# A change to a kernel

A Trainium2 kernel in Tile for eight cores. Each change is traced through the code before it is run; then its result is given, and at the end why.

## The inputs

From the reference program:

~~~python
D_MODEL = 1024
BATCH = 1
SEQ = 256
DEPTH = 2
CHUNK = 64
WINDOW = 128
WIN_CHUNKS = WINDOW // CHUNK
WIN_KEYS = WIN_CHUNKS * CHUNK
ATTN_WIDTH = D_MODEL // 2
POOL_WIDTH = D_MODEL - ATTN_WIDTH
HEAD_DIM = 64
N_Q_HEADS = ATTN_WIDTH // HEAD_DIM
N_KV_HEADS = 2
Q_PER_KV = N_Q_HEADS // N_KV_HEADS
KV_WIDTH = N_KV_HEADS * HEAD_DIM
POOL_WINDOWS = (2, 4, 8, 16)
N_POOL_GROUPS = len(POOL_WINDOWS)
POOL_GROUP_WIDTH = POOL_WIDTH // N_POOL_GROUPS
IN_WIDTH = ATTN_WIDTH + 2 * KV_WIDTH + POOL_WIDTH
D_FF = 2816
N_EXPERTS = 8
TOP_K = 2
N_DENSE = (DEPTH + 1) // 2
N_MOE = DEPTH // 2
RMS_EPS = 1e-6
kernel_name = "hybrid_swa_sink_pool_moe_sandwich"
_drawn_inputs = setup_float32
def setup_float32(seed: int = 0) -> dict:
    key = jax.random.key(0)
    ks = jax.random.split(key, 20)
    f = jnp.float32
    def nrm(k, shape, fan_in):
        return jax.random.normal(k, shape, f) * (fan_in ** -0.5)
    def gain(k, shape):
        return 1.0 + 0.1 * jax.random.normal(k, shape, f)
    return {
        "x": jax.random.normal(ks[0], (BATCH, SEQ, D_MODEL), f),
        "pre_mix_gain": gain(ks[1], (DEPTH, D_MODEL)),
        "w_in": nrm(ks[2], (DEPTH, D_MODEL, IN_WIDTH), D_MODEL),
        "attn_sinks": jax.random.normal(ks[3], (DEPTH, N_Q_HEADS), f),
        "pool_w": nrm(ks[4], (DEPTH, N_POOL_GROUPS, POOL_GROUP_WIDTH, POOL_GROUP_WIDTH), POOL_GROUP_WIDTH),
        "pool_scale": gain(ks[5], (DEPTH, POOL_WIDTH)),
        "attn_out_gain": gain(ks[6], (DEPTH, ATTN_WIDTH)),
        "pool_out_gain": gain(ks[7], (DEPTH, POOL_WIDTH)),
        "w_out": nrm(ks[8], (DEPTH, D_MODEL, D_MODEL), D_MODEL),
        "post_mix_gain": gain(ks[9], (DEPTH, D_MODEL)),
        "pre_ffn_gain": gain(ks[10], (DEPTH, D_MODEL)),
        "post_ffn_gain": gain(ks[11], (DEPTH, D_MODEL)),
        "dense_w_gate": nrm(ks[12], (N_DENSE, D_MODEL, D_FF), D_MODEL),
        "dense_w_up": nrm(ks[13], (N_DENSE, D_MODEL, D_FF), D_MODEL),
        "dense_w_down": nrm(ks[14], (N_DENSE, D_FF, D_MODEL), D_FF),
        "moe_router": nrm(ks[15], (N_MOE, D_MODEL, N_EXPERTS), D_MODEL),
        "moe_w_gate": nrm(ks[16], (N_MOE, N_EXPERTS, D_MODEL, D_FF), D_MODEL),
        "moe_w_up": nrm(ks[17], (N_MOE, N_EXPERTS, D_MODEL, D_FF), D_MODEL),
        "moe_w_down": nrm(ks[18], (N_MOE, N_EXPERTS, D_FF, D_MODEL), D_FF),
    }
def setup_float32(seed=0):
    import zlib
    import numpy as np
    out = dict(_drawn_inputs(seed))
    spreads = {}
    factors = {}
    for name, (base, spread) in spreads.items():
        noise = np.random.default_rng([zlib.crc32(name.encode()), seed]).standard_normal(out[name].shape)
        drawn = base * np.exp(spread * noise) if base else spread * noise
        out[name] = __import__('jax').numpy.asarray(drawn.astype(out[name].dtype))
    for name, factor in factors.items():
        out[name] = (out[name] * factor).astype(out[name].dtype)
    return out
def setup_inputs():
    return {k: jnp.asarray(v).astype(jnp.bfloat16) for k, v in setup_float32(0).items()}
~~~

## The kernel

This version passes the check below. Parts that the changes do not touch are left out, as marked.

~~~python
import ml_dtypes
import numpy as np
from concourse import bass, mybir
BF = mybir.dt.bfloat16
F16 = mybir.dt.float16
F32 = mybir.dt.float32
ACT = mybir.ActivationFunctionType
ALU = mybir.AluOpType
AX = mybir.AxisListType
C8 = ("core_a", "core_b", "hbm")
G8 = [list(range(8))]
EPS = 1e-6
CAP = 128
# ... lines 14 to 27 left out
def _tables():
    p = np.arange(128)
    bias = np.full((8, 128, 512), -1e30, np.float32)
    for h in range(8):
        slope = 2.0 ** -(h + 1)
        for a, off in ((0, 0), (1, 256)):
            nk = 128 if a == 0 else 256
            t = a * 128 + p[:, None]
            s = np.arange(nk)[None, :]
            n = t // 64
            ok = (s // 64 == n) | (s // 64 == n - 1)
            bias[h, :, off : off + nk] = np.where(ok, -slope * np.abs(t - s), -1e30)
    pt = np.zeros((8, 128, 384), np.float32)
    for c in range(8):
        w = (2, 4, 8, 16)[c // 2]
        t = np.arange(256)
        cnt = np.minimum(t + 1, w)
        m = ((t[None, :] - t[:, None] >= 0) & (t[None, :] - t[:, None] < w)) / cnt[None, :]
# ... lines 46 to 74 stand in the diff
            return ps.tile([128, cols], dt, name=name, tag=f"b{k}")
        nc.scalar.preload_act_table_set("natural_log_exp_and_others")
        zt = sb.tile([128, 512], BF, name="zt")
        nc.vector.memset(zt[:], 0.0)
        epst = sb.tile([128, 1], F32, name="epst")
        nc.vector.memset(epst[:], EPS)
        def after(dma, ins):
# ... lines 82 to 94 stand in the diff
        nc.gpsimd.dma_start(out=gr[8:24, 0:64], in_=ins["attn_out_gain"].rearrange("l (r p) -> (l r) p", p=64))
        nc.gpsimd.dma_start(out=gr[8:24, 64:128], in_=ins["pool_out_gain"].rearrange("l (r p) -> (l r) p", p=64))
        def load_win(l):
            w = sb.tile([128, 8, 320], BF, name=f"win{l}", tag="win", bufs=2)
# ... lines 99 to 104 left out
        def load_wout(l):
            w = sb.tile([128, 8, 1024], BF, name=f"wout{l}", tag="wout")
            wout.append(w)
            src = ins["w_out"][l].rearrange("(b r p) f -> b p r f", b=2, p=64)
            def part(q0, q1):
# ... lines 110 to 114 left out
            return part
        win, wout, wout_rest = [], [], []
        load_win(0)()
        bias = sb.tile([128, 2, 256], BF, name="bias")
        nc.sync.dma_start(out=bias[:].rearrange("p a k -> p (a k)"), in_=tb_bias[bass.ds(pid, 1)].rearrange("o p f -> p (o f)"))
        pt = sb.tile([128, 384], F16, name="pt")
# ... lines 121 to 128 stand in the diff
        wr = sb.tile([128, 8, 8], BF, name="wr")
        gL = {}
        with nc.allow_non_contiguous_dma(reason="small"):
            nc.gpsimd.dma_start(out=snk[:], in_=ins["attn_sinks"].rearrange("l o -> o l").broadcast_to([128, 2]))
# ... lines 133 to 139 stand in the diff
                out=g[:], in_=ins[key][l].rearrange("(j c) -> j c", j=4).unsqueeze(1).broadcast_to([4, 32, 256])
            )
            gL[key, l] = g
        load_gain("post_mix_gain", 0)
        load_gain("pre_ffn_gain", 0)
        def late_loads():
# ... lines 146 to 150 left out
            with nc.allow_non_contiguous_dma(reason="small"):
                nc.gpsimd.dma_start(out=wr[:], in_=ins["moe_router"][0].rearrange("(k p) e -> p k e", p=128))
        wout0_part = load_wout(0)
        wout0_part(0, 3)
        dg = sb.tile([128, 8, 352], BF, name="dg", tag="dgu", bufs=2)
        du = sb.tile([128, 8, 352], BF, name="du", tag="dgu", bufs=2)
        dd = sb.tile([128, 3, 1024], BF, name="dd", tag="dd")
        def load_dense(ins_after):
            after(wout0_part(3, 4), ins_after)
            nc.sync.dma_start(out=dg[:], in_=ins["dense_w_gate"][0].rearrange("(k p) f -> p k f", p=128))
            nc.sync.dma_start(out=du[:], in_=ins["dense_w_up"][0].rearrange("(k p) f -> p k f", p=128))
        CH = [(0, 6), (6, 12), (12, 17), (17, 22)]
        wg = sb.tile([128, 8, FF], BF, name="wg")
        wu = sb.tile([128, 8, FF], BF, name="wu")
        WD = [(0, 3, "wdp", 1), (3, 2, "dgu", 2), (5, 2, "dgu", 2), (7, 3, "dd", 1), (10, 2, "win", 2), (12, 2, "win", 2), (14, 8, "wout", 1)]
        wd, wtiles = {}, {}
        def moe_pieces():
# ... lines 168 to 170 left out
            for b, e in CH:
                f = slice(b * 128, e * 128)
# ... lines 173 to 175 left out
            for b, n, tag, nb in WD:
                w = sb.tile([128, n, 1024], BF, name=f"wd{b}", tag=tag, bufs=nb)
# ... lines 178 to 185 stand in the diff
                        yield nc.sync.dma_start(out=wtiles[b][:, i:e, f], in_=sd[:, b + i : b + e, f])
        pieces = moe_pieces()
        def prefetch(n, ins_after):
            for i in range(n):
                d = next(pieces, None)
                if d is not None and i == 0 and ins_after is not None:
                    after(d, ins_after)
# ... lines 193 to 195 left out
        def t(shape, dt, tag):
            n_id[0] += 1
            return sb.tile(shape, dt, name=f"{tag}_{n_id[0]}", tag=tag)
        def bcast(dst, src, tag, **kw):
            with tc.collective(replica_groups=G8, shared_outs=[dst], sems=1) as cc:
                (r,) = cc.sems
                inc = cc.remote_dma_broadcast_einops(dst, src, remote_sem=r, **kw)
                cc.wait_inc(r, inc, acquire=[dst])
# ... lines 204 to 209 left out
        def keep_warm(n, k):
            pw = bank(k, f"pw{n_id[0]}_{k}")
            n_id[0] += 1
            for _ in range(n):
                nc.tensor.matmul(pw[:], lhsT=zt[:, 0:128], rhs=zt[:], start=True, stop=True)
        def sum_sq(x, st, c):
            sq = t([128, 256], BF, "junk")
            nc.scalar.activation(sq[:], x, ACT.Square, accum_out=st[:, c : c + 1])
        def new_stats():
            return t([128, 4], F32, "stats")
        def post_and_pre(x_old, st, f, key, l, key2, l2):
            v = t([128, 256], F32, "v")
            nc.vector.tensor_tensor(v[:], f, gL[key, l][:], op=ALU.mult)
            sum_sq(f, st, 0)
            j2 = t([128, 256], BF, "junk2")
            nc.vector.scalar_tensor_tensor(j2[:], v[:], 2.0, x_old, op0=ALU.mult, op1=ALU.mult, accum_out=st[:, 1:2])
            sum_sq(v[:], st, 2)
            pss = bank(7, f"pss{n_id[0]}")
            nc.tensor.matmul(pss[:, 0:4], lhsT=c32[:, 0:128], rhs=st[:], start=True, stop=True)
            keep_warm(8, 3)
# ... lines 230 to 232 left out
            nc.vector.scalar_tensor_tensor(sc[:, 1:2], sc[:, 2:3], r[:, 0:1], sc[:, 1:2], op0=ALU.mult, op1=ALU.add)
            nc.vector.scalar_tensor_tensor(sc[:, 3:4], sc[:, 1:2], r[:, 0:1], sc[:, 3:4], op0=ALU.mult, op1=ALU.add)
            xn = t([128, 256], F32, f"x{key}{l}")
            nc.vector.scalar_tensor_tensor(xn[:], v[:], r[:, 0:1], x_old, op0=ALU.mult, op1=ALU.add)
            r2 = inv_sqrt(sc[:, 3:4], 1.0 / 1024, [128, 1], "rstd2")
# ... lines 238 to 265 stand in the diff
            nc.tensor.matmul(ps_s[:], lhsT=ident, rhs=bias[:].rearrange("p a k -> p (a k)"), start=True, stop=False)
            pvu = [bank(2 + a, f"pvu{l}{a}") for a in range(2)]
            proj_vu(pvu[0], w, 0)
            qT = t([64, 256], F16, "qT")
            kT = t([64, 256], F16, "kT")
            nc.scalar.activation(qT[:], pq[0:64, 0:256], ACT.Copy, scale=0.125)
            nc.vector.tensor_copy(kT[:], pk[64:128, 0:256])
# ... lines 273 to 275 left out
            vu = t([128, 2, 192], F16, "vu")
            nm = t([128, 2], F32, "nm")
            nc.vector.reduce_max(nm[:], s2, axis=AX.X, negate=True)
            nc.scalar.copy(vu[:, 0], pvu[0][:, 0:192])
            e = t([128, 2, 256], F16, "e")
            den = t([128, 2], F32, "den")
            ri = t([128, 2], F32, "ri")
            pr = t([128, 2, 256], F16, "pr")
            for a in range(2):
                nk = 129 if a == 0 else 256
                nc.scalar.activation(e[:, a, 0:nk], s2[:, a, 0:nk], ACT.Exp, bias=nm[:, a : a + 1], accum_out=den[:, a : a + 1])
            nc.vector.tensor_copy(vu[:, 1], pvu[1][:, 0:192])
            for a in range(2):
                nc.vector.reciprocal(ri[:, a : a + 1], den[:, a : a + 1])
                nk = 128 * (a + 1)
                nc.vector.tensor_scalar(pr[:, a, 0:nk], e[:, a, 0:nk], ri[:, a : a + 1], None, op0=ALU.mult)
# ... lines 292 to 295 left out
            pT = t([128, 384], F16, "pT")
# ... lines 297 to 314 left out
            sent = nc.vector.tensor_copy(yv[0:64], pya[0:64, 0:256])
# ... lines 316 to 320 left out
            yr = t([128, 8, 32], F16, "yr")
            bcast(yr[:], y[:], f"y{l}", rearrange="R p S f -> S p R f")
            if l == 0:
                late_loads()
            sq = t([128, 8, 32], BF, "ysq")
            nc.scalar.activation(sq[:], yr[:], ACT.Square)
            pss = bank(7, f"pyss{l}")
            for r in range(8):
                nc.tensor.matmul(pss[:, 0:32], lhsT=cb[:, 0:128], rhs=sq[:, r, :], start=(r == 0), stop=(r == 7))
            keep_warm(4, 3)
            ygd = t([128, 8, 32], F32, "ygd")
            nc.vector.tensor_tensor(ygd[:], yr[:], yg_of(l).unsqueeze(2).broadcast_to([128, 8, 32]), op=ALU.mult)
            rs = inv_sqrt(pss[:, 0:32], 1.0 / 512, [128, 32], "yrs")
            yn = t([128, 8, 32], F16, "yn")
            nc.vector.tensor_tensor(yn[:], ygd[:], rs[:].unsqueeze(1).broadcast_to([128, 8, 32]), op=ALU.mult)
            po = bank(1, f"po{l}")
            for r in range(8):
                for j in range(4):
                    nc.tensor.matmul(
# ... lines 340 to 343 left out
                        stop=(r == 7),
                        tile_position=(0, j * 32),
# ... lines 346 to 385 stand in the diff
        rs0 = inv_sqrt(ssum[:], 1.0 / 1024, [128, 2], "rs0")
        keep_warm(9, 6)
        pgr = bank(7, "pgr")
        nc.tensor.matmul(pgr[:, 0:24], lhsT=gr[:], rhs=ident[0:24, 0:24], start=True, stop=True)
        nc.vector.tensor_copy(gpy[:], pgr[:, 0:24])
        keep_warm(4, 6)
        dr = sb.tile([128, 2, 128], F16, name="dr")
        for a in range(2):
            nc.vector.tensor_scalar(dr[:, a], ident, rs0[:, a : a + 1], None, op0=ALU.mult)
        for a in range(2):
            for b in range(2):
                pt0 = bank(a * 2 + b, f"pt0{a}{b}")
                for k in range(4):
                    nc.tensor.matmul(
                        pt0[:, k * 128 : (k + 1) * 128],
                        lhsT=x0[:, a, (b * 4 + k) * 128 : (b * 4 + k + 1) * 128],
# ... lines 402 to 406 left out
                if nv:
                    nc.vector.tensor_tensor(
                        hT0[:, b * 4 : b * 4 + nv, a * 128 : (a + 1) * 128],
                        pt0[:, 0 : nv * 128].rearrange("p (k f) -> p k f", k=nv),
                        gpy[:, b * 4 : b * 4 + nv].unsqueeze(2).broadcast_to([128, nv, 128]),
                        op=ALU.mult,
                    )
                if b == 1:
                    for k in range(nv, 4):
                        nc.scalar.activation(
                            hT0[:, 4 + k, a * 128 : (a + 1) * 128],
# ... lines 418 to 421 left out
        def proj_vu0(pvu, w, a):
            for k in range(8):
                nc.tensor.matmul(
                    pvu[:, 0:192], lhsT=hT0[:, k, a * 128 : (a + 1) * 128], rhs=w[:, k, 128:320], start=(k == 0), stop=(k == 7)
                )
        st = new_stats()
        x1, h = mix(0, lambda k: hT0[:, k, :], proj_vu0, xo_b[:], st, "pre_ffn_gain", 0)
        def after_hf(i):
            after(nc.sync.dma_start(out=dd[:, 0:2], in_=ins["dense_w_down"][0, 0:256].rearrange("(k p) f -> p k f", p=128)), i)
            nc.sync.dma_start(out=dd[0:96, 2], in_=ins["dense_w_down"][0, 256:352])
# ... lines 432 to 512 stand in the diff
            for j in range(4):
                inc += cc.remote_dma_broadcast_einops(
                    hall[:, :, j * 256 : (j + 1) * 256],
                    h[j * 32 : (j + 1) * 32, :],
                    remote_sem=r,
                    repeat="R (a i) c -> S (R i) a c",
                    sizes={"a": 2},
                )
            cc.wait_inc(r, inc, acquire=[hall[:]])
# ... lines 522 to 534 stand in the diff
        nc.scalar.activation(ex[:], lg[:], ACT.Exp, bias=nmx[:])
        nc.scalar.preload_act_table_set("silu_and_others")
        gm = sb.tile([32, 8], F32, name="gm")
        dn = sb.tile([32, 1], F32, name="dn")
        nc.vector.scalar_tensor_tensor(gm[:], lg[:], mx[:, 1:2], ex[:], op0=ALU.is_ge, op1=ALU.mult, accum_out=dn[:])
# ... lines 540 to 595 stand in the diff
            for z, ww in ((0, wg), (1, wu)):
                for q in range(2):
                    o = (gi * 2 + q) * 128
                    for k in range(8):
                        nc.tensor.matmul(
                            pgu[:, (z * 2 + q) * CAP : (z * 2 + q + 1) * CAP],
                            lhsT=ww[:, k, o : o + 128],
                            rhs=hg[:, k],
# ... lines 604 to 609 stand in the diff
            nc.vector.scalar_tensor_tensor(
                act[:, gi * 2 : gi * 2 + 2].rearrange("p m c -> p (m c)"), th[:], ASC, pgu[:, n : 2 * n], op0=ALU.mult, op1=ALU.mult
            )
        n_slots = nc.values_load(
            cnt[0:1, 0:1], min_val=0, max_val=256, skip_runtime_bounds_check_because="a count over 256 tokens"
# ... lines 615 to 630 stand in the diff
                        nc.tensor.matmul(
                            pg[:, 0:128],
                            lhsT=hall[:, a, bass.ds(i * 128, 128)],
                            rhs=sel2[:, a],
                            start=(a == 0),
                            stop=(a == 1),
                        )
# ... lines 638 to 644 stand in the diff
                    nc.tensor.transpose(psT2[:, a * 128 : (a + 1) * 128], sel2[:, a], ident)
# ... lines 646 to 652 stand in the diff
                                pgu2[:, z * 128 : (z + 1) * 128],
                                lhsT=ww[:, k, bass.ds(i * 128, 128)],
                                rhs=hg2[:, k],
# ... lines 656 to 659 left out
                    nc.scalar.activation(sg2[:], pgu2[:, 0:128], ACT.Silu)
                    nc.vector.scalar_tensor_tensor(
                        act2[:, bass.ds(i, 1)].rearrange("p o c -> p (o c)"), sg2[:], ASC, pgu2[:, 128:256], op0=ALU.mult, op1=ALU.mult
                    )
                py2 = [bank(4 + hf, f"py2{hf}") for hf in range(2)]
                for hf in range(2):
                    nc.tensor.matmul(py2[hf][:], lhsT=zt[:, 0:128], rhs=zt[:], start=True, stop=False)
                for w0, wn, *_ in WD:
                    with tc.For_i(0, wn) as i:
                        for hf in range(2):
                            nc.tensor.matmul(
                                py2[hf][:],
                                lhsT=act2[:, bass.ds(i + w0, 1)].rearrange("p o c -> p (o c)"),
                                rhs=wtiles[w0][:, bass.ds(i, 1), hf * 512 : (hf + 1) * 512].rearrange("p o f -> p (o f)"),
# ... lines 674 to 710 stand in the diff
        nc.vector.tensor_tensor(v[:], f, gL["post_ffn_gain", 1][:], op=ALU.mult)
        pss = bank(7, "pssz")
        nc.tensor.matmul(pss[:, 0:1], lhsT=c32[:, 0:128], rhs=st[:, 0:1], start=True, stop=True)
# ... lines 714 to 720 stand in the diff
                incs[j // 2] += cc.remote_dma_broadcast_einops(
                    ob[j // 2][:, :, (j % 2) * 256 : (j % 2 + 1) * 256],
                    x4[j * 32 : (j + 1) * 32, :],
                    remote_sem=cc.sems[j // 2],
                    repeat="R (a i) c -> S (R i) a c",
                    sizes={"a": 2},
                )
            for hf in range(2):
                cc.wait_inc(cc.sems[hf], incs[hf], acquire=[ob[hf][:]])
        ov = out[0].rearrange("(r a i) d -> a r i d", r=8, a=2)
        for hf in range(2):
            nc.sync.dma_start(out=ov[0][:, :, hf * 512 : (hf + 1) * 512], in_=ob[hf][:, 0])
            nc.scalar.dma_start(out=ov[1][:, :, hf * 512 : (hf + 1) * 512], in_=ob[hf][:, 1])
~~~

## The check

Each version is built for the chip and then run in the instruction-level simulator with its race detector on. The run must end, and the outputs must be finite and agree with the reference within bounds. A version can fail by a data race, a semaphore race, a deadlock, NaN or inf, wrong values, a read of memory that it has not written, or a refusal by the build. The simulator fills memory that was never written with NaN and refuses most reads of bytes that still belong to an earlier tile. Tile gives a tile its slot at its first write; tiles of one tag take their slots in the order in which the code first writes them, while other ready work may be reordered; a deadlock over slots is found when the kernel is built. The race detector takes semaphore waits and drains, with what follows from them, as order. Queue order serves between TensorE's matmuls and transposes, except in the row-tile case below; on another engine it does not order a compute instruction's write after an earlier compute instruction's read, whatever the distance. It also counts as data races, when nothing orders them, two engines on one PSUM bank and 32-partition quadrant, reads included; two matmuls from different row tiles of one tiling mode into one bank and quadrant; and two Pool instructions in which different Q7 cores both read or both write the same 16 partitions, the cores being counted from each operand's start partition. A wait on an engine's compute instruction covers its earlier compute instructions. Most reads of SBUF or PSUM bytes last written under another tensor's name are refused, padding included.

## Change 1, to the kernel above

~~~diff
--- before.py
+++ after.py
@@ -46,29 +46,27 @@
         m = m - np.eye(256)
         pt[c, :, 0:256] = m[0:128, :]
         pt[c, :, 256:384] = m[128:256, 128:256]
-    c16 = np.zeros((128, 128 + 64), np.float32)
+    c16 = np.zeros((128, 128 + 64 + 128), np.float32)
     c16[:, 0:128] = np.eye(128)
     for a in range(2):
         for i in range(16):
             c16[p % 16 == i, 128 + a * 32 + a * 16 + i] = 1.0 / ASC
-    cb = np.zeros((128, 384), np.float32)
+    c16[:, 192:] = np.arange(128)[None, :] - 512
+    cb = np.zeros((128, 512), np.float32)
     cb[:, 0:128] = (p[:, None] // 64) == (p[None, :] // 64)
-    cb[:, 128:256] = p[:, None] < p[None, :]
+    cb[:, 128:256] = (p[:, None] < p[None, :]) - 512.0 * np.eye(128)
     cb[:, 256:384] = 1.0
-    c32 = np.zeros((128, 256), np.float32)
-    c32[:, 0:128] = (p[:, None] % 32) == (p[None, :] % 32)
-    c32[:, 128:] = np.arange(128)[None, :]
+    cb[:, 384:] = (p[:, None] % 32) == (p[None, :] % 32)
     return (
         bias.astype(ml_dtypes.bfloat16),
         pt.astype(np.float16),
         c16.astype(np.float16),
         cb.astype(ml_dtypes.bfloat16),
-        c32,
     )
 def kernel(tc, ins, outs):
     nc = tc.nc
     out = outs[0]
-    tb_bias, tb_pt, tb_16, tb_b, tb_32 = [nc.inline_tensor(t, name=f"tab{i}") for i, t in enumerate(_tables())]
+    tb_bias, tb_pt, tb_16, tb_b = [nc.inline_tensor(t, name=f"tab{i}") for i, t in enumerate(_tables())]
     pid = nc.sync.partition_id()
     with tc.sbuf_pool(name="sb", bufs=1) as sb, tc.psum_pool(name="ps", bufs=1) as ps, tc.manual_schedule():
         def bank(k, name, dt=F32, cols=512):
@@ -82,13 +80,14 @@
             tc.add_manual_dep(
                 dma.ins, ins.ins.name, mybir.DependencyInfo(mybir.DependencyClass.Sync, mybir.DependencyReason.DATA), reason="pacing"
             )
-        x0 = sb.tile([128, 2, 1024], BF, name="x0", tag="big", bufs=3)
+        x0 = sb.tile([128, 2, 1024], BF, name="x0", tag="big", bufs=2)
         xsrc = ins["x"][0].rearrange("(a p) d -> p a d", p=128)
         nc.sync.dma_start(out=x0[:, 0], in_=xsrc[:, 0])
         nc.scalar.dma_start(out=x0[:, 1], in_=xsrc[:, 1])
-        c16 = sb.tile([128, 192], F16, name="c16")
+        c16 = sb.tile([128, 320], F16, name="c16")
         nc.scalar.dma_start(out=c16[:], in_=tb_16[:, :])
         ident = c16[:, 0:128]
+        iota = c16[:, 192:320]
         gr = sb.tile([24, 128], BF, name="gr")
         gpy = sb.tile([128, 24], F32, name="gpy")
         nc.scalar.dma_start(out=gr[0:8], in_=ins["pre_mix_gain"][0].rearrange("(k p) -> k p", p=128))
@@ -121,8 +120,8 @@
         nc.sync.dma_start(out=pt[:], in_=tb_pt[bass.ds(pid, 1)].rearrange("o p f -> p (o f)"))
         xo_b = sb.tile([128, 256], BF, name="xo_b")
         nc.sync.dma_start(out=xo_b[:], in_=ins["x"][0, bass.ds(pid * 32, 32)].rearrange("t (j c) -> j t c", j=4))
-        c32 = sb.tile([128, 256], F32, name="c32")
-        cb = sb.tile([128, 384], BF, name="cb")
+        c32 = sb.tile([128, 128], F32, name="c32")
+        cb = sb.tile([128, 512], BF, name="cb")
         poolw = sb.tile([128, 2, 64], BF, name="poolw")
         psc = sb.tile([128, 2], F32, name="psc")
         snk = sb.tile([128, 2], F32, name="snk")
@@ -133,7 +132,7 @@
             nc.gpsimd.dma_start(out=psc[64:128], in_=ins["pool_scale"].rearrange("l p -> p l"))
             nc.sync.dma_start(out=poolw[:], in_=ins["pool_w"].rearrange("l o p f -> p l (o f)"))
             nc.sync.dma_start(out=cb[:], in_=tb_b[:, :])
-            nc.sync.dma_start(out=c32[:], in_=tb_32[:, :])
+            nc.gpsimd.tensor_copy(c32[:], cb[:, 384:512])
         def load_gain(key, l):
             g = sb.tile([128, 256], BF, name=f"g_{key}{l}")
             nc.gpsimd.dma_start(
@@ -178,8 +177,8 @@
                 wtiles[b] = w
                 for i in range(n):
                     wd[b + i] = w[:, i]
-            for hf in range(2):
-                f = slice(hf * 512, (hf + 1) * 512)
+            for c0, cn in RANGES:
+                f = slice(c0, c0 + cn)
                 for b, n, *_ in WD:
                     for i in range(0, n, 4):
                         e = min(n, i + 4)
@@ -238,28 +237,37 @@
             h = t([128, 256], F16, f"h{key2}{l2}")
             nc.vector.scalar_tensor_tensor(h[:], xn[:], r2[:, 0:1], gL[key2, l2][:], op0=ALU.mult, op1=ALU.mult)
             return xn, h
-        def own_T(h, tag, on_sent):
-            pT = bank(6, f"pT{tag}", F16, 256)
+        def send_T(h, tag, on_sent):
+            hT = t([128, 2, 128], F16, f"hTo{tag}")
+            pT = [bank(6 + c2, f"pT{tag}{c2}", F16, 128) for c2 in range(2)]
             for c2 in range(2):
-                nc.tensor.transpose(pT[:, c2 * 128 : (c2 + 1) * 128], h[:, c2 * 128 : (c2 + 1) * 128], ident)
-            keep_warm(8 if tag != "e" else 1, 3)
-            hT = t([128, 256], F16, f"hTo{tag}")
-            on_sent(nc.vector.tensor_copy(hT[:], pT[:, 0:256]))
-            return hT
-        def gather_T(hT, tag):
-            hA = sb.tile([128, 8, 256], F16, name=f"hA{tag}", tag="big", bufs=3)
-            bcast(hA[:], hT[:], tag, repeat="R p f -> S p R f")
+                nc.tensor.transpose(pT[c2][:, 0:128], h[:, c2 * 128 : (c2 + 1) * 128], ident)
+            nc.vector.tensor_copy(hT[:, 0], pT[0][:, 0:128])
+            on_sent(nc.scalar.copy(hT[:, 1], pT[1][:, 0:128]))
+            if tag == "e":
+                keep_warm(1, 3)
+                return hT
+            keep_warm(7, 3)
+            hA = [sb.tile([128, 8, 128], F16, name=f"hA{tag}{c2}", tag="bigh", bufs=6) for c2 in range(2)]
+            with tc.collective(replica_groups=G8, shared_outs=[hA[0][:], hA[1][:]], sems=2) as cc:
+                incs = [
+                    cc.remote_dma_broadcast_einops(hA[c2][:], hT[:, c2], remote_sem=cc.sems[c2], repeat="R p f -> S p R f")
+                    for c2 in range(2)
+                ]
+                for c2 in range(2):
+                    cc.wait_inc(cc.sems[c2], incs[c2], acquire=[hA[c2][:]])
             return hA
+        KS = (0, 2, 4, 6, 1, 3, 5, 7)
         def mix(l, rhs, proj_vu, x_old, st, key2, l2):
             w = win[l]
             ps_s = bank(4, f"s{l}")
             s2 = ps_s[:].rearrange("p (a k) -> p a k", a=2)
             pq = bank(0, f"pq{l}")
             pk = bank(1, f"pk{l}")
-            for k in range(8):
-                nc.tensor.matmul(pq[0:64, 0:256], lhsT=w[:, k, 0:64], rhs=rhs(k), start=(k == 0), stop=(k == 7))
+            for k in KS:
+                nc.tensor.matmul(pq[0:64, 0:256], lhsT=w[:, k, 0:64], rhs=rhs(k), start=(k == KS[0]), stop=(k == KS[-1]))
                 nc.tensor.matmul(
-                    pk[64:128, 0:256], lhsT=w[:, k, 64:128], rhs=rhs(k), start=(k == 0), stop=(k == 7), tile_position=(0, 64)
+                    pk[64:128, 0:256], lhsT=w[:, k, 64:128], rhs=rhs(k), start=(k == KS[0]), stop=(k == KS[-1]), tile_position=(0, 64)
                 )
             nc.vector.tensor_copy(bias[:, 0, 128:129], snk[:, l : l + 1])
             nc.vector.tensor_copy(bias[:, 1, 0:1], snk[:, l : l + 1])
@@ -346,40 +354,40 @@
                     )
             keep_warm(5, 3)
             return post_and_pre(x_old, st, po[:, 0:256], "post_mix_gain", l, key2, l2)
-        def exchange_sum(emit_half, tag):
-            rv = [sb.tile([128, 2, 512], F16, name=f"rv{tag}{hf}", tag="bigh", bufs=4) for hf in range(2)]
-            pf = bank(6, f"pf{tag}")
-            with tc.collective(replica_groups=G8, shared_outs=[rv[0][:], rv[1][:]], sems=2) as cc:
+        RANGES = ((0, 512), (512, 256), (768, 256))
+        def exchange_sum(emit, tag, pf):
+            rv = [sb.tile([128, 2, n], F16, name=f"rv{tag}{q}", tag="bigh", bufs=6) for q, (_, n) in enumerate(RANGES)]
+            with tc.collective(replica_groups=G8, shared_outs=[r[:] for r in rv], sems=3) as cc:
                 incs = []
-                for hf in range(2):
-                    part = emit_half(hf)
+                for q in range(3):
+                    part = emit(q)
                     incs.append(
                         cc.remote_dma_broadcast_einops(
-                            rv[hf][:], part[:], remote_sem=cc.sems[hf], rearrange="R (S i) a f -> S (R i) a f"
+                            rv[q][:], part[:], remote_sem=cc.sems[q], rearrange="R (S i) a f -> S (R i) a f"
                         )
                     )
-                for hf in range(2):
-                    cc.wait_inc(cc.sems[hf], incs[hf], acquire=[rv[hf][:]])
-            for hf in range(2):
+                for q in range(3):
+                    cc.wait_inc(cc.sems[q], incs[q], acquire=[rv[q][:]])
+            for q, (c0, n) in enumerate(RANGES):
                 for a in range(2):
-                    for j in range(2):
-                        jj = hf * 2 + j
+                    for j in range(n // 256):
+                        jj = c0 // 256 + j
                         nc.tensor.matmul(
                             pf[jj * 32 : (jj + 1) * 32, 0:256],
                             lhsT=c16[:, 128 + a * 32 : 160 + a * 32],
-                            rhs=rv[hf][:, a, j * 256 : (j + 1) * 256],
+                            rhs=rv[q][:, a, j * 256 : (j + 1) * 256],
                             start=(a == 0),
                             stop=(a == 1),
                             tile_position=(0, jj * 32),
                         )
             return pf[:, 0:256]
         ss0 = sb.tile([128, 2, 2], F32, name="ss0")
-        h0 = sb.tile([128, 2, 1024], F16, name="h0", tag="big", bufs=3)
-        hT0 = sb.tile([128, 8, 256], F16, name="hT0", tag="big", bufs=3)
+        hT0 = sb.tile([128, 8, 256], F16, name="hT0", tag="big", bufs=2)
         for a in range(2):
-            nc.scalar.activation(h0[:, a, 0:512], x0[:, a, 0:512], ACT.Square, accum_out=ss0[:, a, 0:1])
+            h0 = sb.tile([128, 2, 512], BF, name=f"h0{a}", tag="bigh", bufs=6)
+            nc.scalar.activation(h0[:, 0], x0[:, a, 0:512], ACT.Square, accum_out=ss0[:, a, 0:1])
             nc.vector.scalar_tensor_tensor(
-                h0[:, a, 512:1024], x0[:, a, 512:1024], 1.0, x0[:, a, 512:1024], op0=ALU.mult, op1=ALU.mult, accum_out=ss0[:, a, 1:2]
+                h0[:, 1], x0[:, a, 512:1024], 1.0, x0[:, a, 512:1024], op0=ALU.mult, op1=ALU.mult, accum_out=ss0[:, a, 1:2]
             )
         ssum = sb.tile([128, 2], F32, name="ssum")
         nc.vector.tensor_tensor(ssum[:], ss0[:, :, 0], ss0[:, :, 1], op=ALU.add)
@@ -432,81 +440,86 @@
             load_win(1)()
             wout_rest.append(load_wout(1))
             wout_rest[0](0, 2)
-        hF = gather_T(own_T(h, "f0", after_hf), "f0")
+        hF = send_T(h, "f0", after_hf)
         st = new_stats()
         sum_sq(x1[:], st, 3)
         def nat(hA, k):
             j, c2 = k // 2, k % 2
-            return hA[:, :, c2 * 128 + j * 32 : c2 * 128 + (j + 1) * 32]
+            return hA[c2][:, :, j * 32 : (j + 1) * 32]
         nc.scalar.preload_act_table_set("silu_and_others")
         actT = sb.tile([128, 3, 256], F16, name="dact")
+        pgu = [bank(3 + m, f"pgu{m}") for m in range(3)]
+        def dense_gu(m, z, ks):
+            n = 128 if m < 2 else 96
+            for k in ks:
+                nc.tensor.matmul(
+                    pgu[m][0:n, z * 256 : (z + 1) * 256],
+                    lhsT=(dg, du)[z][:, k, m * 128 : m * 128 + n],
+                    rhs=nat(hF, k),
+                    start=(k == KS[0]),
+                    stop=(k == KS[-1]),
+                )
+        for m in range(3):
+            dense_gu(m, 0, KS[0:4])
         for m in range(3):
             n = 128 if m < 2 else 96
-            pgu = bank(3 + m, f"pgu{m}")
-            for wi, ww in enumerate((dg, du)):
-                for k in range(8):
-                    nc.tensor.matmul(
-                        pgu[0:n, wi * 256 : (wi + 1) * 256],
-                        lhsT=ww[:, k, m * 128 : m * 128 + n],
-                        rhs=nat(hF, k),
-                        start=(k == 0),
-                        stop=(k == 7),
-                    )
+            dense_gu(m, 0, KS[4:8])
+            dense_gu(m, 1, KS)
             th = t([128, 256], F32, "th")
-            nc.scalar.activation(th[0:n], pgu[0:n, 0:256], ACT.Silu)
+            nc.scalar.activation(th[0:n], pgu[m][0:n, 0:256], ACT.Silu)
             for a in range(2):
                 nc.vector.scalar_tensor_tensor(
                     actT[0:n, m, a * 128 : (a + 1) * 128].rearrange("p (r i) -> p r i", r=8),
                     th[0:n].rearrange("p (r b i) -> p b r i", r=8, b=2)[:, a],
                     ASC,
-                    pgu[0:n, 256:512].rearrange("p (r b i) -> p b r i", r=8, b=2)[:, a],
+                    pgu[m][0:n, 256:512].rearrange("p (r b i) -> p b r i", r=8, b=2)[:, a],
                     op0=ALU.mult,
                     op1=ALU.mult,
                 )
-        def dense_half(hf):
-            part = sb.tile([128, 2, 512], F16, name=f"part0{hf}", tag="bigh", bufs=4)
-            for a in range(2):
-                pd = bank((0, 1, 6, 7)[a * 2 + hf], f"pd{a}{hf}")
-                for m in range(3):
-                    n = 128 if m < 2 else 96
-                    nc.tensor.matmul(
-                        pd[:],
-                        lhsT=actT[0:n, m, a * 128 : (a + 1) * 128],
-                        rhs=dd[0:n, m, hf * 512 : (hf + 1) * 512],
-                        start=(m == 0),
-                        stop=(m == 2),
-                    )
-                if a:
-                    sent = nc.scalar.copy(part[:, a], pd[:])
-                else:
-                    nc.vector.tensor_copy(part[:, a], pd[:])
-            if hf:
+        def dense_part(q):
+            c0, cn = RANGES[q]
+            part = sb.tile([128, 2, cn], F16, name=f"part0{q}", tag="bigh", bufs=6)
+            pd = [bank((0, 6, 0)[q] + a, f"pd{a}{q}") for a in range(2)]
+            for ms in ((0, 1), (2,)):
+                for a in range(2):
+                    for m in ms:
+                        n = 128 if m < 2 else 96
+                        nc.tensor.matmul(
+                            pd[a][:, 0:cn],
+                            lhsT=actT[0:n, m, a * 128 : (a + 1) * 128],
+                            rhs=dd[0:n, m, c0 : c0 + cn],
+                            start=(m == 0),
+                            stop=(m == 2),
+                        )
+            nc.vector.tensor_copy(part[:, 0], pd[0][:, 0:cn])
+            sent = nc.scalar.copy(part[:, 1], pd[1][:, 0:cn])
+            if q == 2:
                 nc.scalar.preload_act_table_set("natural_log_exp_and_others")
                 after(wout_rest[0](2, 4), sent)
                 prefetch(1, None)
                 keep_warm(5, 3)
             return part
-        f = exchange_sum(dense_half, "0")
+        f = exchange_sum(dense_part, "0", bank(2, "pf0"))
         keep_warm(4, 3)
         x2, h = post_and_pre(x1[:], st, f, "post_ffn_gain", 0, "pre_mix_gain", 1)
-        hM = gather_T(own_T(h, "m1", lambda i: prefetch(6, i)), "m1")
+        hM = send_T(h, "m1", lambda i: prefetch(6, i))
         st = new_stats()
         sum_sq(x2[:], st, 3)
         def proj_vu1(pvu, w, a):
-            for k in range(8):
-                o = (k % 2) * 128 + (k // 2) * 32
+            for k in KS:
+                j, c2 = k // 2, k % 2
                 for r in range(4):
                     nc.tensor.matmul(
                         pvu[r * 32 : (r + 1) * 32, 0:192],
-                        lhsT=hM[:, a * 4 + r, o : o + 32],
+                        lhsT=hM[c2][:, a * 4 + r, j * 32 : (j + 1) * 32],
                         rhs=w[:, k, 128:320],
-                        start=(k == 0),
-                        stop=(k == 7),
+                        start=(k == KS[0]),
+                        stop=(k == KS[-1]),
                         tile_position=(0, r * 32),
                     )
         x3, h = mix(1, lambda k: nat(hM, k), proj_vu1, x2[:], st, "pre_ffn_gain", 1)
-        hTo = own_T(h, "e", lambda i: prefetch(1, i))
-        hall = sb.tile([128, 2, 1024], F16, name="hall", tag="big", bufs=3)
+        hTo = send_T(h, "e", lambda i: prefetch(1, i))
+        hall = sb.tile([128, 2, 1024], F16, name="hall", tag="big", bufs=2)
         with tc.collective(replica_groups=G8, shared_outs=[hall[:]], sems=1) as cc:
             (r,) = cc.sems
             inc = 0
@@ -522,13 +535,14 @@
         pl = bank(7, "pl")
         for k in range(8):
             j, c2 = k // 2, k % 2
-            o = c2 * 128 + j * 32
-            nc.tensor.matmul(pl[0:32, 0:8], lhsT=hTo[:, o : o + 32], rhs=wr[:, k, :], start=(k == 0), stop=(k == 7))
+            nc.tensor.matmul(pl[0:32, 0:8], lhsT=hTo[:, c2, j * 32 : (j + 1) * 32], rhs=wr[:, k, :], start=(k == 0), stop=(k == 7))
         keep_warm(9, 3)
         lg = sb.tile([32, 8], F32, name="lg")
         nc.vector.tensor_copy(lg[:], pl[0:32, 0:8])
         mx = sb.tile([32, 8], F32, name="mx")
         nc.vector.max(mx[:], lg[:])
+        mkt = sb.tile([32, 8], BF, name="mkt")
+        nc.vector.tensor_scalar(mkt[:], lg[:], mx[:, 1:2], None, op0=ALU.is_ge)
         nmx = sb.tile([32, 1], F32, name="nmx")
         nc.vector.tensor_scalar(nmx[:], mx[:, 0:1], -1.0, None, op0=ALU.mult)
         ex = sb.tile([32, 8], F32, name="ex")
@@ -540,56 +554,66 @@
         rdn = sb.tile([32, 1], F32, name="rdn")
         nc.vector.reciprocal(rdn[:], dn[:])
         gt = sb.tile([32, 8], F32, name="gt")
-        nc.vector.tensor_scalar(gt[:], gm[:], rdn[:, 0:1], None, op0=ALU.mult)
+        prefetch(100, nc.vector.tensor_scalar(gt[:], gm[:], rdn[:, 0:1], None, op0=ALU.mult))
+        mk = sb.tile([128, 2], BF, name="mk")
         ge = sb.tile([128, 2], F32, name="ge")
-        bcast(ge[:], gt[:], "ge", rearrange="R (a i) S -> S (R i) a", sizes={"a": 2})
-        mk = sb.tile([128, 2], BF, name="mk")
-        nc.vector.tensor_scalar(mk[:], ge[:], 0.0, None, op0=ALU.is_gt)
-        ppos = bank(7, "ppos")
-        nc.tensor.matmul(ppos[:, 0:2], lhsT=cb[:, 128:256], rhs=mk[:], start=True, stop=False)
-        nc.tensor.matmul(ppos[:, 1:2], lhsT=cb[:, 256:384], rhs=mk[:, 0:1], start=False, stop=True)
+        with tc.collective(replica_groups=G8, shared_outs=[mk[:], ge[:]], sems=2) as cc:
+            rr = {"rearrange": "R (a i) S -> S (R i) a", "sizes": {"a": 2}}
+            inc0 = cc.remote_dma_broadcast_einops(mk[:], mkt[:], remote_sem=cc.sems[0], **rr)
+            inc1 = cc.remote_dma_broadcast_einops(ge[:], gt[:], remote_sem=cc.sems[1], **rr)
+            cc.wait_inc(cc.sems[0], inc0, acquire=[mk[:]])
+            cc.wait_inc(cc.sems[1], inc1, acquire=[ge[:]])
+        pos = bank(7, "ppos")
+        nc.tensor.matmul(pos[:, 0:2], lhsT=cb[:, 128:256], rhs=mk[:], start=True, stop=False)
+        nc.tensor.matmul(pos[:, 1:2], lhsT=cb[:, 256:384], rhs=mk[:, 0:1], start=False, stop=True)
         for a in range(2):
-            nc.tensor.matmul(ppos[:, 2:3], lhsT=cb[:, 256:384], rhs=mk[:, a : a + 1], start=(a == 0), stop=(a == 1))
-        cnt = sb.tile([128, 1], mybir.dt.int32, name="cnt")
-        nc.vector.tensor_copy(cnt[:], ppos[:, 2:3])
-        pos = sb.tile([128, 2], F32, name="pos")
-        nc.vector.tensor_copy(pos[:], ppos[:, 0:2])
-        pqs = [bank(k, f"pq{k}") for k in range(4)]
-        for k in range(4):
-            nc.tensor.matmul(pqs[k][:], lhsT=zt[:, 0:128], rhs=zt[:], start=True, stop=False)
+            nc.tensor.matmul(pos[:, 2:3], lhsT=cb[:, 256:384], rhs=mk[:, a : a + 1], start=(a == 0), stop=(a == 1))
+        pqs = {}
+        def open_pq(k, qa):
+            b = bank(k, f"pq{k}")
+            c = 0
+            for q, a in qa:
+                n = RANGES[q][1]
+                pqs[q, a] = b[:, c : c + n]
+                c += n
+            nc.tensor.matmul(b[:, 0:c], lhsT=zt[:, 0:128], rhs=zt[:, 0:c], start=True, stop=False)
+        open_pq(0, ((0, 0),))
+        open_pq(1, ((0, 1),))
+        open_pq(2, ((1, 0), (1, 1)))
+        open_pq(3, ((2, 0),))
         sel = sb.tile([128, 2, CAP], F16, name="sel")
         selg = sb.tile([128, 2, CAP], F16, name="selg")
-        mk32 = sb.tile([128, 2], F32, name="mk32")
-        prefetch(100, nc.vector.tensor_copy(mk32[:], mk[:]))
         for a in range(2):
-            nc.vector.tensor_scalar(
-                sel[:, a], c32[:, 128 : 128 + CAP], pos[:, a : a + 1], mk32[:, a : a + 1], op0=ALU.is_equal, op1=ALU.mult
-            )
-        hg = sb.tile([128, 8, CAP], F16, name="hg", tag="big", bufs=3)
-        for b in range(2):
-            pg = bank(4 + b, f"pg{b}")
-            for k in range(4):
+            nc.vector.tensor_scalar(sel[:, a], iota[:, 0:CAP], pos[:, a : a + 1], None, op0=ALU.is_equal)
+        hg = sb.tile([128, 8, CAP], F16, name="hg", tag="big", bufs=2)
+        for b in range(4):
+            pg = bank(4 + b if b < 3 else 6, f"pg{b}")
+            for k in range(2):
                 for a in range(2):
                     nc.tensor.matmul(
                         pg[:, k * CAP : (k + 1) * CAP],
-                        lhsT=hall[:, a, (b * 4 + k) * 128 : (b * 4 + k + 1) * 128],
+                        lhsT=hall[:, a, (b * 2 + k) * 128 : (b * 2 + k + 1) * 128],
                         rhs=sel[:, a],
                         start=(a == 0),
                         stop=(a == 1),
                     )
-            if b:
-                nc.scalar.copy(hg[:, 4:8], pg[:, 0 : 4 * CAP])
-            else:
-                nc.vector.tensor_copy(hg[:, 0:4], pg[:, 0 : 4 * CAP])
+            (nc.scalar.copy if b % 2 else nc.vector.tensor_copy)(
+                hg[:, b * 2 : b * 2 + 2].rearrange("p k c -> p (k c)"), pg[:, 0 : 2 * CAP]
+            )
         for a in range(2):
             nc.vector.tensor_scalar(
-                selg[:, a], c32[:, 128 : 128 + CAP], pos[:, a : a + 1], ge[:, a : a + 1], op0=ALU.is_equal, op1=ALU.mult
+                selg[:, a], iota[:, 0:CAP], pos[:, a : a + 1], ge[:, a : a + 1], op0=ALU.is_equal, op1=ALU.mult
             )
-        psT = bank(7, "psT", F16, 256)
-        for a in range(2):
-            nc.tensor.transpose(psT[0:CAP, a * 128 : (a + 1) * 128], selg[:, a], ident)
+        posb = sb.tile([128, 2], F32, name="posb")
+        nc.vector.tensor_scalar(posb[:], pos[:, 0:2], float(CAP), None, op0=ALU.subtract)
+        cnt = sb.tile([128, 1], mybir.dt.int32, name="cnt")
+        nc.vector.tensor_copy(cnt[:], pos[:, 2:3])
         sT = sb.tile([128, 2, 128], F16, name="sT")
-        nc.vector.tensor_copy(sT[0:CAP], psT[0:CAP, 0:256])
+        def transpose_sel():
+            psT = bank(7, "psT", F16, 256)
+            for a in range(2):
+                nc.tensor.transpose(psT[0:CAP, a * 128 : (a + 1) * 128], selg[:, a], ident)
+            nc.vector.tensor_copy(sT[0:CAP].rearrange("p a c -> p (a c)"), psT[0:CAP, 0:256])
         act = sb.tile([128, 22, CAP], F16, name="mact")
         for gi in range(11):
             pgu = bank(4 + gi % 3, f"pgu{gi}m")
@@ -604,6 +628,8 @@
                             start=(k == 0),
                             stop=(k == 7),
                         )
+            if gi == 0:
+                transpose_sel()
             n = 2 * CAP
             th = sb.tile([128, n], F32, name=f"mth{gi}", tag="mth", bufs=2)
             nc.scalar.activation(th[:], pgu[:, 0:n], ACT.Silu)
@@ -615,16 +641,11 @@
         )
         def overflow():
             with tc.If(n_slots > CAP):
-                pos2 = sb.tile([128, 2], F32, name="pos2")
-                nc.vector.tensor_scalar(pos2[:], pos[:], float(CAP), None, op0=ALU.subtract)
                 sel2 = sb.tile([128, 2, 128], F16, name="sel2")
-                hg2 = sb.tile([128, 8, 128], F16, name="hg2", tag="big", bufs=3)
+                hg2 = sb.tile([128, 8, 128], F16, name="hg2", tag="bigh", bufs=6)
                 sT2 = sb.tile([128, 2, 128], F16, name="sT2")
-                iota = c32[:, 128:256]
                 for a in range(2):
-                    nc.vector.tensor_scalar(
-                        sel2[:, a], iota, pos2[:, a : a + 1], mk32[:, a : a + 1], op0=ALU.is_equal, op1=ALU.mult
-                    )
+                    nc.vector.tensor_scalar(sel2[:, a], iota, posb[:, a : a + 1], None, op0=ALU.is_equal)
                 with tc.For_i(0, 8) as i:
                     pg = bank(4, "pg2")
                     for a in range(2):
@@ -638,7 +659,7 @@
                     nc.vector.tensor_copy(hg2[:, bass.ds(i, 1)].rearrange("p o c -> p (o c)"), pg[:, 0:128])
                 for a in range(2):
                     nc.vector.tensor_scalar(
-                        sel2[:, a], iota, pos2[:, a : a + 1], ge[:, a : a + 1], op0=ALU.is_equal, op1=ALU.mult
+                        sel2[:, a], iota, posb[:, a : a + 1], ge[:, a : a + 1], op0=ALU.is_equal, op1=ALU.mult
                     )
                 psT2 = bank(5, "psT2", F16, 256)
                 for a in range(2):
@@ -646,7 +667,7 @@
                 nc.vector.tensor_copy(sT2[:].rearrange("p a c -> p (a c)"), psT2[:, 0:256])
                 act2 = sb.tile([128, 22, 128], F16, name="act2")
                 with tc.For_i(0, 22) as i:
-                    pgu2 = bank(6, "pgu2")
+                    pgu2 = bank(5, "pgu2")
                     for z, ww in ((0, wg), (1, wu)):
                         for k in range(8):
                             nc.tensor.matmul(
@@ -674,37 +695,37 @@
                                 start=False,
                                 stop=False,
                             )
-                ye2 = sb.tile([128, 1024], F16, name="ye2", tag="big", bufs=3)
+                ye2 = sb.tile([128, 1024], F16, name="ye2", tag="bigh", bufs=6)
                 for hf in range(2):
                     nc.tensor.matmul(py2[hf][:, 0:32], lhsT=zt[:, 0:128], rhs=zt[:, 0:32], start=False, stop=True)
                     nc.vector.tensor_copy(ye2[:, hf * 512 : (hf + 1) * 512], py2[hf][:])
+                for q, (c0, cn) in enumerate(RANGES):
                     for a in range(2):
-                        nc.tensor.matmul(
-                            pqs[a * 2 + hf][:], lhsT=sT2[:, a], rhs=ye2[:, hf * 512 : (hf + 1) * 512], start=False, stop=False
-                        )
-        def moe_half(hf):
-            py = bank(7 - hf * 3, f"py{hf}")
+                        nc.tensor.matmul(pqs[q, a], lhsT=sT2[:, a], rhs=ye2[:, c0 : c0 + cn], start=False, stop=False)
+        def moe_part(q):
+            c0, cn = RANGES[q]
+            py = bank((7, 4, 5)[q], f"py{q}")
             for m in range(22):
                 nc.tensor.matmul(
-                    py[0:CAP, :], lhsT=act[:, m], rhs=wd[m][:, hf * 512 : (hf + 1) * 512], start=(m == 0), stop=(m == 21)
+                    py[0:CAP, 0:cn], lhsT=act[:, m], rhs=wd[m][:, c0 : c0 + cn], start=(m == 0), stop=(m == 21)
                 )
-            if hf == 0:
+            if q == 0:
                 overflow()
-            ye = sb.tile([128, 512], F16, name=f"ye{hf}")
-            nc.vector.tensor_copy(ye[0:CAP, 0:256], py[0:CAP, 0:256])
-            nc.scalar.copy(ye[0:CAP, 256:512], py[0:CAP, 256:512])
-            part = sb.tile([128, 2, 512], F16, name=f"part1{hf}", tag="bigh", bufs=4)
+            ye = sb.tile([128, cn], F16, name=f"ye{q}", tag="ye", bufs=2)
+            nc.vector.tensor_copy(ye[0:CAP], py[0:CAP, 0:cn])
+            part = sb.tile([128, 2, cn], F16, name=f"part1{q}", tag="bigh", bufs=6)
             for a in range(2):
-                pq = pqs[a * 2 + hf]
-                nc.tensor.matmul(pq[:], lhsT=sT[0:CAP, a], rhs=ye[0:CAP, :], start=False, stop=True)
+                nc.tensor.matmul(pqs[q, a], lhsT=sT[0:CAP, a], rhs=ye[0:CAP, :], start=False, stop=(q != 1 or a == 1))
+            for a in range(2):
                 if a:
-                    nc.scalar.copy(part[:, a], pq[:])
+                    nc.scalar.copy(part[:, a], pqs[q, a])
                 else:
-                    nc.vector.tensor_copy(part[:, a], pq[:])
-            if hf:
+                    nc.vector.tensor_copy(part[:, a], pqs[q, a])
+            if q == 2:
                 nc.scalar.preload_act_table_set("natural_log_exp_and_others")
             return part
-        f = exchange_sum(moe_half, "1")
+        open_pq(6, ((2, 1),))
+        f = exchange_sum(moe_part, "1", bank(0, "pf1"))
         st = new_stats()
         sum_sq(f, st, 0)
         v = t([128, 256], F32, "v")
@@ -714,7 +735,7 @@
         r = inv_sqrt(pss[:, 0:1], 1.0 / 1024, [128, 1], "rstd")
         x4 = sb.tile([128, 256], BF, name="x4")
         nc.vector.scalar_tensor_tensor(x4[:], v[:], r[:, 0:1], x3[:], op0=ALU.mult, op1=ALU.add)
-        ob = [sb.tile([128, 2, 512], BF, name=f"ob{hf}", tag="bigh", bufs=4) for hf in range(2)]
+        ob = [sb.tile([128, 2, 512], BF, name=f"ob{hf}", tag="bigh", bufs=6) for hf in range(2)]
         with tc.collective(replica_groups=G8, shared_outs=[ob[0][:], ob[1][:]], sems=2) as cc:
             incs = [0, 0]
             for j in range(4):
~~~

### Trace

1. Hunks in diff order.
 - Tables: `c16` gains columns 192:320 (iota minus 512); `cb` grows to 512 columns, with a −512 diagonal in 128:256 and a mod-32 mask in 384:512; the `c32` table goes.
 - Loads: `x0` under `big` with `bufs=2`; `iota` becomes a `c16` slice; `c32` is [128,128].
 - `c32` is filled by `nc.gpsimd.tensor_copy` from `cb`.
 - `moe_pieces`: three column ranges.
 - `send_T` replaces `own_T`/`gather_T`: banks 6 and 7, two `bigh` outputs, two sems; `KS` order in `mix`.
 - `exchange_sum`: three ranges, three sems, `pf` passed in; `h0` split under `bigh`, BF.
 - Dense: `pgu` in banks 3 to 5, `dense_part` on banks 0/1, 6/7, 0/1.
 - Router: `mkt` sent beside `gt`; `pos` stays in bank 7; `pqs` packed by `open_pq`.
 - Gather over four `pg`; `transpose_sel` at `gi == 0`; `posb`; overflow tiles in `bigh`, `pgu2` in bank 5.
 - `moe_part`: `py` on banks 7, 4, 5; `ob` with `bufs=6`.

2. Do the new constants survive their dtypes? `np.arange(128)[None, :] - 512` spans −512 to −385, exact in fp16. −512, 0 and 1 are exact in bf16. `cb[:, 256:384] = 1.0` precedes `cb[:, 384:] = ...` and does not overlap it. c32 is a 0/1 mask, so the bf16 to fp32 cast is exact.

3. Who writes `c32` before its first read? `nc.sync.dma_start(out=cb[:]...)` fills all 512 columns, then Pool copies cb[:, 384:512] into all 128 columns; the matmul in `post_and_pre` reads c32[:, 0:128]. Tile tracks both dependencies. Both operands are SBUF, which Pool can access. The old c32[:, 128:256] readers in the printed lines all become `iota`.

4. Rank arithmetic. `pos[:, 0:2]` gets the sum over p<t of mk[p], minus 512·mk[t]; column 1 then adds the count of column 0. A selected token of rank r holds r−512; ranks 0 and 127 meet iota −512 and −385. Rank 128 holds −384 and meets nothing. An unselected token holds a value ≥ 0 and meets nothing, so dropping `mk32` is sound. `posb` subtracts 128: rank 128 becomes −512, rank 0 becomes −640 (no match), and an unselected token is at least −128 (no match). The overflow selection is correct too.

5. Accumulation bits in bank 7: the first matmul starts over 0:2, the second adds on column 1 without start, then column 2 starts afresh. That start clears bits for the bank but not data, as the Trainium skill's PSUM page states; columns 0 and 1 are complete by then. They hold.

6. May `pos[:, a : a + 1]` in PSUM be a pointer scalar for `tensor_scalar` with `iota` in SBUF? The skill's PSUM page lets VectorE read PSUM and does not count pointer scalars toward its one PSUM tensor input. The scalar is fp32 and `ge` is fp32, so the pair in `selg` shares a dtype. Every read of `pos` (`sel`, `selg`, `posb`, `cnt`) is emitted before `transpose_sel()` first writes `psT` in bank 7. No stale read arises.

7. The two-sem router send. `mkt` is [32,8] BF, fully written by `is_ge`; `gt` is fully written. Each sender supplies partitions R·16+i for a = 0, 1; eight senders cover 128 × 2 in both `mk` and `ge`. Each wait has its own sem and inc, so neither can be met by the other's increments. BF `mk` matches BF `cb` in the matmul.

8. `send_T`: the two transposes write F16 to F16 in separate banks; DVE fills hT[:,0], ACT fills hT[:,1], each read by its own send. k = 2j+c2, and `hA[c2][:, :, j * 32 : (j + 1) * 32]` gives [128,8,32], the feature block d = 256j+128c2 as before. Tag "e" returns hT and `pl` indexes `hTo[:, c2, ...]`, consistently.

9. `KS` starts with 0 and ends with 7, covering all eight once. In dense, banks 3, 4, 5 each open z=0 with k 0,2,4,6. Then m=0 finishes 1,3,5,7 before z=1 starts in that bank, and m=1, 2 do likewise. So here a start never clears an open group's bits. `keep_warm(7, 3)` precedes `pgu[0]`'s first write on tag b3.

10. Dense parts: q=0 on banks 0/1, q=1 on 6/7, q=2 on 0/1 after the copies release q=0. `pf0` in bank 2 is first written after the collective. Within a part, pd[0] and pd[1] hold one open group per bank. Widths 512, 256, 256 match `dd` slices, `part`, `rv` and the pf column tiles jj = 0,1 / 2 / 3.

11. Slots of `big` (2): x0, hT0, hall, hg in order of first write. hall waits for x0, last read in the first transposes; hg waits for hT0, last read in mix 0. During the gather only hall and hg are live. There is no cycle.

12. Slots of `bigh` (6): h00, h01, hAf00, hAf01, then three rv0 and three part0. The last four of those take slots of h0 (done) and hAf0 (its last read is dense gate/up). Then hAm1 takes two freed slots. In the second exchange: rv1 ×3, hg2, ye2, part10 fill six; part11 and part12 follow once hg2 and ye2 are released, and both end inside `overflow()`. Assigning rv at its send rather than at entry gives the same peak of six. No wait depends on a later tile. `ob` follows with rv read and parts sent.

13. Space: `big` loses 4096 B and `bigh` gains 2 × 2048 = 4096 B. c32 loses 512 B, c16 and cb gain 256 B each. `ye` stays at two slots of 1024 B. Growth is negligible.

14. Packed `pqs`: q0 in banks 0 and 1, q1 both halves in bank 2, (2,0) in bank 3, (2,1) in bank 6. `open_pq(6, ...)` comes after the gi loop, so pg2, pg3 and the bank-6 `pgu` tiles are finished. Overflow moved `pgu2` to bank 5, off bank 6; py0 in bank 7 survives overflow, whose own tiles use 4 and 5.

15. Bank 2 at q=1: does the second group clear the first? Neither data matmul has start; the one opening over 0:512 set the bits, so each adds. `stop` is set only on a == 1, and both matmuls precede both copies. Then DVE reads 0:256 while ACT reads 256:512 of one bank, which the skill's PSUM page names a collision. Both slices belong to one tile `b`, and Tile serializes any same-bank pair of two engines within a tensor, so the reads are ordered.

16. `pf1` is bank 0, whose pq0 tile is last read by the copy in `moe_part(0)`; pf1's first matmul is after all three parts. `sT` is written at gi 0, before `moe_part` reads it.

17. Prefetch: `RANGES` is bound before the generator reaches the down-weight loop, provided the omitted gate/up pieces take the first yields; the first prefetch itself runs after the binding anyway. `prefetch(100, ...)` drains the rest, with all the down pieces in it: 8 pieces × 3 ranges = 24. Its slots (`dgu`, `dd`, `win`, `wout`) were last read in dense or mix 1, before the router. It waits on `gt`, which needs none of these weights, so the earlier position cannot block the router.

18. Forecast: no step leads to a failure. The riskiest new access is the DVE and ACT pair of reads of the shared bank 2 in `moe_part(1)`, closed by the common tile `b` and the same-bank ordering. Remaining doubt lies in the PSUM pointer scalar, reuse of overflow tiles' slots after the If, and the 2-byte remote elements. A pass is expected.

Verdict before the run: it passes the check (chance of passing: 81 in 100).

### Result

The version passed the check.

## Why change 1 passed

A near version was refused by the build:

~~~text
ValueError: Not enough space for pool "sb" with 209.25 kb per partition, max_allocated=0 in MemoryType.SB. There was 207.8740234375 kb per partition left
Pool allocated at kernel.py:83
~~~

From that version to this one (the hunks that bear on the fault; 2 others are left out):

~~~diff
--- before.py
+++ after.py
@@ -81,5 +81,5 @@
                 dma.ins, ins.ins.name, mybir.DependencyInfo(mybir.DependencyClass.Sync, mybir.DependencyReason.DATA), reason="pacing"
             )
-        x0 = sb.tile([128, 2, 1024], BF, name="x0", tag="big", bufs=3)
+        x0 = sb.tile([128, 2, 1024], BF, name="x0", tag="big", bufs=2)
         xsrc = ins["x"][0].rearrange("(a p) d -> p a d", p=128)
         nc.sync.dma_start(out=x0[:, 0], in_=xsrc[:, 0])
@@ -383,10 +383,10 @@
             return pf[:, 0:256]
         ss0 = sb.tile([128, 2, 2], F32, name="ss0")
-        h0 = sb.tile([128, 2, 1024], F16, name="h0", tag="big", bufs=3)
-        hT0 = sb.tile([128, 8, 256], F16, name="hT0", tag="big", bufs=3)
+        hT0 = sb.tile([128, 8, 256], F16, name="hT0", tag="big", bufs=2)
         for a in range(2):
-            nc.scalar.activation(h0[:, a, 0:512], x0[:, a, 0:512], ACT.Square, accum_out=ss0[:, a, 0:1])
+            h0 = sb.tile([128, 2, 512], BF, name=f"h0{a}", tag="bigh", bufs=6)
+            nc.scalar.activation(h0[:, 0], x0[:, a, 0:512], ACT.Square, accum_out=ss0[:, a, 0:1])
             nc.vector.scalar_tensor_tensor(
-                h0[:, a, 512:1024], x0[:, a, 512:1024], 1.0, x0[:, a, 512:1024], op0=ALU.mult, op1=ALU.mult, accum_out=ss0[:, a, 1:2]
+                h0[:, 1], x0[:, a, 512:1024], 1.0, x0[:, a, 512:1024], op0=ALU.mult, op1=ALU.mult, accum_out=ss0[:, a, 1:2]
             )
         ssum = sb.tile([128, 2], F32, name="ssum")
@@ -520,5 +520,5 @@
         x3, h = mix(1, lambda k: nat(hM, k), proj_vu1, x2[:], st, "pre_ffn_gain", 1)
         hTo = send_T(h, "e", lambda i: prefetch(1, i))
-        hall = sb.tile([128, 2, 1024], F16, name="hall", tag="big", bufs=3)
+        hall = sb.tile([128, 2, 1024], F16, name="hall", tag="big", bufs=2)
         with tc.collective(replica_groups=G8, shared_outs=[hall[:]], sems=1) as cc:
             (r,) = cc.sems
@@ -569,12 +569,22 @@
         for a in range(2):
             nc.tensor.matmul(pos[:, 2:3], lhsT=cb[:, 256:384], rhs=mk[:, a : a + 1], start=(a == 0), stop=(a == 1))
-        pqs = [bank(k, f"pq{k}") for k in range(4)]
-        for k in range(4):
-            nc.tensor.matmul(pqs[k][:], lhsT=zt[:, 0:128], rhs=zt[:], start=True, stop=False)
+        pqs = {}
+        def open_pq(k, qa):
+            b = bank(k, f"pq{k}")
+            c = 0
+            for q, a in qa:
+                n = RANGES[q][1]
+                pqs[q, a] = b[:, c : c + n]
+                c += n
+            nc.tensor.matmul(b[:, 0:c], lhsT=zt[:, 0:128], rhs=zt[:, 0:c], start=True, stop=False)
+        open_pq(0, ((0, 0),))
+        open_pq(1, ((0, 1),))
+        open_pq(2, ((1, 0), (1, 1)))
+        open_pq(3, ((2, 0),))
         sel = sb.tile([128, 2, CAP], F16, name="sel")
         selg = sb.tile([128, 2, CAP], F16, name="selg")
         for a in range(2):
             nc.vector.tensor_scalar(sel[:, a], iota[:, 0:CAP], pos[:, a : a + 1], None, op0=ALU.is_equal)
-        hg = sb.tile([128, 8, CAP], F16, name="hg", tag="big", bufs=3)
+        hg = sb.tile([128, 8, CAP], F16, name="hg", tag="big", bufs=2)
         for b in range(4):
             pg = bank(4 + b if b < 3 else 6, f"pg{b}")
@@ -633,5 +643,5 @@
             with tc.If(n_slots > CAP):
                 sel2 = sb.tile([128, 2, 128], F16, name="sel2")
-                hg2 = sb.tile([128, 8, 128], F16, name="hg2", tag="big", bufs=3)
+                hg2 = sb.tile([128, 8, 128], F16, name="hg2", tag="bigh", bufs=6)
                 sT2 = sb.tile([128, 2, 128], F16, name="sT2")
                 for a in range(2):
@@ -686,12 +696,11 @@
                                 stop=False,
                             )
-                ye2 = sb.tile([128, 1024], F16, name="ye2", tag="big", bufs=3)
+                ye2 = sb.tile([128, 1024], F16, name="ye2", tag="bigh", bufs=6)
                 for hf in range(2):
                     nc.tensor.matmul(py2[hf][:, 0:32], lhsT=zt[:, 0:128], rhs=zt[:, 0:32], start=False, stop=True)
                     nc.vector.tensor_copy(ye2[:, hf * 512 : (hf + 1) * 512], py2[hf][:])
+                for q, (c0, cn) in enumerate(RANGES):
                     for a in range(2):
-                        nc.tensor.matmul(
-                            pqs[a * 2 + hf][:], lhsT=sT2[:, a], rhs=ye2[:, hf * 512 : (hf + 1) * 512], start=False, stop=False
-                        )
+                        nc.tensor.matmul(pqs[q, a], lhsT=sT2[:, a], rhs=ye2[:, c0 : c0 + cn], start=False, stop=False)
         def moe_part(q):
             c0, cn = RANGES[q]
~~~

The tightest place is SBUF space. The change raises `bigh` from four to six slots of 2048 B (`[128, 2, 512]` at two bytes), 4096 B more per partition. It pays by taking `big` from three slots to two, and a `big` slot is 2 × 1024 × 2 = 4096 B.

The near version already had six `bigh` slots but kept `big` at `bufs=3`. The build refused it: 209.25 kb wanted, 207.874 kb left, about 1.376 kb over. The differing lines set `bufs=2` on `x0`, `hT0`, `hall` and `hg`, and move `h0`, `hg2` and `ye2` into `bigh`, whose slots already hold 2048 B. By the printed hunks the sum becomes 205.25 kb, about 2.624 kb under. The rule, that a tag costs its slots times its largest tile, comes from the code and the language of pools; the limit comes from the message.

Two `big` slots suffice because the order of first writes is `x0`, `hT0`, `hall`, `hg`. `hall` needs `x0` done after the first transposes, and `hg` needs `hT0` done after mix 0.

The packed bank 2 holds too: one opening matmul with `start=True` covers both slices, neither data matmul starts, and both slices belong to one tile, so Tile orders the two engines' reads.

On a chip. No chip run of this version is shown, and a pass in the simulator leaves that open.

The trace in hindsight. Step 13 decided the space: −4096 B against +4096 B, and −512 B against 256 + 256 B, recount exactly. It compared with the earlier kernel and formed no total against the limit; the near version's message supplies that. Steps 11 and 12 show that the smaller `big` and the shared `bigh` do not block each other.

The gate and up yields ahead of step 17's down pieces rest on left-out lines, though its 24 down pieces recount. The result settles, for the check, the PSUM pointer scalar, the two-byte remote elements and the slots of `hg2` and `ye2`. Whether the overflow arm ran is not shown.

To carry over. When a change gives one pool tag more slots, add slots times largest tile for that tag and look for the tag that pays for it; then check in first-write order that the shrunken tag's earlier tiles are finished.
